# A change to a kernel

A Trainium2 kernel in raw Bass for eight cores. Each change is traced through the code before it is run; then its result is given, and at the end why.

## The inputs

From the reference program:

~~~python
D_MODEL = 1024
BATCH = 8
SEQ = 2048
DEPTH = 1
PLE_DIM = 256
D_FF = 2816
CONV_CH = 512
CONV_K = 3
SSM_WIDTH = 512
SSM_GROUP = 16
SSM_GROUPS = SSM_WIDTH // SSM_GROUP
SSM_STATE = 64
ALPHA = (2.0 * DEPTH) ** 0.25
BETA = (8.0 * DEPTH) ** -0.25
LN_EPS = 1e-5
IN_COLS = 3 * CONV_CH + SSM_WIDTH + 2 * D_MODEL
def setup_inputs(seed: int = 0) -> dict:
    key = jax.random.key(seed)
    ks = jax.random.split(key, 40)
    f32 = jnp.float32
    nrm = lambda k, shape, s: (jax.random.normal(k, shape, f32) * s)
    L = DEPTH
    def gain(k):
        return 1.0 + nrm(k, (L, D_MODEL), 0.01)
    def bias(k, n=D_MODEL):
        return nrm(k, (L, n), 0.01)
    n_idx = jnp.arange(SSM_STATE, dtype=f32)
    lam_re = -0.5 + nrm(ks[20], (L, SSM_GROUPS, SSM_STATE), 0.01)
    lam_im = math.pi * n_idx[None, None, :] + nrm(ks[21], (L, SSM_GROUPS, SSM_STATE), 0.01)
    log_step = jax.random.uniform(ks[22], (L, SSM_GROUPS), f32,
                                  math.log(0.001), math.log(0.1))
    return {
        "x": jax.random.normal(ks[0], (BATCH, SEQ, D_MODEL), f32),
        "p": jax.random.normal(ks[1], (DEPTH, BATCH, SEQ, PLE_DIM), f32),
        "ffn1_w_in": nrm(ks[2], (L, D_MODEL, 2 * D_FF), D_MODEL ** -0.5),
        "ffn1_w_out": nrm(ks[3], (L, D_FF, D_MODEL), BETA * D_FF ** -0.5),
        "ln1_g": gain(ks[4]),
        "ln1_b": bias(ks[5]),
        "mix_w_in": nrm(ks[6], (L, D_MODEL, IN_COLS), D_MODEL ** -0.5),
        "conv_w": nrm(ks[7], (L, CONV_K, CONV_CH), CONV_K ** -0.5),
        "conv_b": bias(ks[8], CONV_CH),
        "conv_w_out": nrm(ks[9], (L, CONV_CH, D_MODEL), BETA * CONV_CH ** -0.5),
        "ssm_lam_re": lam_re,
        "ssm_lam_im": lam_im,
        "ssm_log_step": log_step,
        "ssm_b_re": nrm(ks[23], (L, SSM_GROUPS, SSM_STATE, SSM_GROUP), (2.0 * SSM_GROUP) ** -0.5),
        "ssm_b_im": nrm(ks[24], (L, SSM_GROUPS, SSM_STATE, SSM_GROUP), (2.0 * SSM_GROUP) ** -0.5),
        "ssm_c_re": nrm(ks[25], (L, SSM_GROUPS, SSM_GROUP, SSM_STATE), (2.0 * SSM_STATE) ** -0.5),
        "ssm_c_im": nrm(ks[26], (L, SSM_GROUPS, SSM_GROUP, SSM_STATE), (2.0 * SSM_STATE) ** -0.5),
        "ssm_d": nrm(ks[27], (L, SSM_GROUPS, SSM_GROUP), 1.0),
        "ssm_w_glu": nrm(ks[28], (L, SSM_WIDTH, 2 * D_MODEL), BETA * SSM_WIDTH ** -0.5),
        "mix_w_out": nrm(ks[29], (L, D_MODEL, D_MODEL), BETA * D_MODEL ** -0.5),
        "ln2_g": gain(ks[10]),
        "ln2_b": bias(ks[11]),
        "ffn2_w_in": nrm(ks[12], (L, D_MODEL, 2 * D_FF), D_MODEL ** -0.5),
        "ffn2_w_out": nrm(ks[13], (L, D_FF, D_MODEL), BETA * D_FF ** -0.5),
        "ln3_g": gain(ks[14]),
        "ln3_b": bias(ks[15]),
        "ple_w_in": nrm(ks[16], (L, PLE_DIM, D_MODEL), BETA * PLE_DIM ** -0.5),
        "ple_w_gate": nrm(ks[17], (L, D_MODEL, D_MODEL), D_MODEL ** -0.5),
        "ln4_g": gain(ks[18]),
        "ln4_b": bias(ks[19]),
    }
~~~

## The kernel

This version passes the check below. Parts that the changes do not touch are left out, as marked.

~~~python
import math
from contextlib import ExitStack
import numpy as np
import concourse.bass as bass
import concourse.mybir as mybir
from concourse.bass_utils import run_bass_kernel_spmd
F32 = mybir.dt.float32
BF16 = mybir.dt.bfloat16
U8 = mybir.dt.uint8
AF = mybir.ActivationFunctionType
ALU = mybir.AluOpType
D = 1024
SEQ = 2048
DFF = 2816
NF = DFF // 128
NJ = NF // 2
PLE = 256
ALPHA = 2.0 ** 0.25
EPS = 1e-5
NCORES = 8
PT_AFTER = (32, 33, 34, 35)
CAST_AFTER = (33, 34, 35)
TP_AFTER = (37, 39, 41, 42)
PRE = 4
ROT_BEHIND = (1, 4, 6, 7)
CAST_BEHIND = {0: 3, 1: 4, 2: 5, 4: 6, 5: 7}
MERGE = [(ft, th) for ft in (2, 3, 0, 1, 4, 5, 6, 7) for th in range(2)]
MERGE_N = {u: i for i, u in enumerate(MERGE)}
WCH = [(0, 6), (6, 12), (12, 17), (17, 22)]
KB = 1024
def chunk_of(k):
    return [i for i, (a, b) in enumerate(WCH) if a <= k < b][0]
def mixer_order():
    def cc(ct):
        return [("cc", ct, th) for th in range(2)]
    def cb(ct):
        return [("cb", ct, th) for th in range(2)]
    def gx(ft):
        return [("gx", ft, th) for th in range(2)]
    def gc(ft):
        return [("gc", ft, th) for th in range(2)]
    def su(a, b):
        return [("su", s) for s in range(a, b)]
    def half(th):
        return [("cc", 0, th), ("cc", 1, th)]
# ... lines 46 to 50 left out
    for ft, th in MERGE:
        out += [("gs", ft, th), ("ga", ft, th)]
    return out
CCN = {k[1:]: i for i, k in enumerate([k for k in mixer_order() if k[0] == "cc"])}
def units(m, st):
    n = 4 + st
    return [(f, th) for th in range(2) for f in range(n)] + [(f, th) for f in range(n, NF) for th in range(2)]
UNITS = {(m, st): units(m, st) for m in range(2) for st in range(2)}
UN = {(m, st) + u: i for m, st in UNITS for i, u in enumerate(UNITS[m, st])}
def psum_order():
    out = []
    def unit(m, st, i):
        out.append(("f", m, st) + UNITS[m, st][i])
        if m == 0 and st == 0 and i in PT_AFTER:
            out.append(("pt", PT_AFTER.index(i)))
        if m == 0 and st == 0 and i in TP_AFTER:
            out.append(("tp", TP_AFTER.index(i)))
# ... lines 68 to 95 left out
PSN = {k: i for i, k in enumerate(psum_order())}
ONE_BANK = ("su", "cb", "ut", "st", "gx", "ga", "t")
def banks_of_uses():
    out, last, seen, b = {}, {}, [0] * 8, 0
    for k in psum_order():
        n = 1 if k[0] in ONE_BANK or k[0] == "gc" and k[2] < PRE else 2
        if b + n > 8:
            b = 0
        out[k] = (b, seen[b], [p for p in {last[i]: 0 for i in range(b, b + n) if i in last}])
        seen[b] += 1
        last.update((i, k) for i in range(b, b + n))
        b = (b + n) % 8
    return out
BANKS = banks_of_uses()
def weight_order():
    out = []
    for m in range(2):
        a, b, c = ((0, 1, 2), (1, 0, 2))[m]
        if m == 0:
            out += [(("f", 0, 0, j), j % 3) for j in range(NJ)]
        else:
            out += [(("f", 1, 0, j), (0, 3, 2, 1)[j] if j < 4 else (0, 2, 1)[(j - 4) % 3]) for j in range(NJ)]
        out += [(("cc", m, 0), c), (("su", m), a), (("cb", m), b), (("cc", m, 1), c)]
        out += [(("gc", m, 0), a), (("gc", m, 1), c), (("gc", m, 2), b), (("gc", m, 3), a)]
# ... lines 120 to 123 left out
WSLOT = dict(weight_order())
WKEYS = [k for k, _ in weight_order()]
WN = {k: [j for j in WKEYS if WSLOT[j] == WSLOT[k]].index(k) for k in WKEYS}
FWN = {k: [j for j in WKEYS if WSLOT[j] == WSLOT[k] and j[0] == "f"].index(k) for k in WKEYS if k[0] == "f"}
# ... lines 128 to 134 left out
    if key[0] == "cb":
        return ("cb", key[1], 3, 1)
    if key[0] == "gc":
        return ("gc", key[1], 2 * key[2] + 1, 1)
    if key[0] == "gs":
        return ("ga", key[1], 2 * key[2] + 1, 1)
    return ("pg", key[1], 7)
LN_SEQ = [{"o": (k[1], 2 * k[-2]), "mo": (k[1], 1), "pe": (k[1], 3)}[k[0]] + (k[-1],)
          for k in psum_order() if k[0] in ("o", "mo", "pe")]
LN_N = {k: i for i, k in enumerate(LN_SEQ)}
def tile_no(m, ln, s):
    return LN_N[m, ln, s]
def build_program():
    nc = bass.Bass("TRN2", target_bir_lowering=False)
    es = ExitStack()
    def din(name, shape):
        return nc.dram_tensor(name, list(shape), F32, kind="ExternalInput").ap()
    x_d = din("x", (SEQ, D))
    xt_d = din("x_t", (2, 2, 128, 4096))
    pt_d = din("p_t", (2, 128, 2048))
    wi_d = [din("ffn%d_w_in" % i, (NJ, 128, 4096)) for i in (1, 2)]
    wo_d = [din("ffn%d_w_out" % i, (128, NF, D)) for i in (1, 2)]
    lng_d = [din("ln%d_g" % i, (1, D)) for i in range(1, 5)]
    lnb_d = [din("ln%d_b" % i, (1, D)) for i in range(1, 5)]
    mcc_d = din("mix_w_cc_ch", (2, 128, 4096))
# ... lines 160 to 170 left out
    cs_d = nc.dram_tensor("phasors", [128, 2, 16, 128], F32).ap()
    out_d = nc.dram_tensor("out", [SEQ, D], F32, kind="ExternalOutput").ap()
    OFF = {}
    cur = 0
    for name, nbytes in (("X", 32 * KB), ("XT", 16 * KB), ("GB", 8 * KB), ("R1", 44 * KB), ("R2", 44 * KB),
                         ("R3", 24 * KB), ("S5C", 24 * KB), ("MISC", 16000)):
        OFF[name] = cur
        cur += nbytes
    arena = es.enter_context(nc.sbuf_tensor("arena", [128, cur], U8))
    def view(off, dtype, shape):
        n = 1
        for s in shape:
            n *= s
        a = arena[:, off:off + n * (4 if dtype == F32 else 2)].bitcast(dtype)
        if len(shape) == 1:
            return a
        names = " ".join("d%d" % i for i in range(len(shape)))
        kw = {"d%d" % i: shape[i] for i in range(len(shape) - 1)}
        return a.rearrange("p (%s) -> p %s" % (names, names), **kw)
    mo = OFF["MISC"]
    def misc(shape, dtype=F32):
        nonlocal mo
        n = 1
        for s in shape:
            n *= s
        v = view(mo, dtype, shape)
        mo = (mo + n * (4 if dtype == F32 else 2) + 63) // 64 * 64
        return v
    R1o, R2o = OFF["R1"], OFF["R2"]
    X = view(OFF["X"], F32, [8, 1024])
    XT = view(OFF["XT"], BF16, [8, 1024])
    GB = view(OFF["GB"], F32, [2, 1024])
    H = view(R1o, BF16, [NF, 1024])
    WOUT = view(R2o, BF16, [NF, 1024])
    WS = [view(OFF["R3"] + 8 * KB * i, BF16, [4096]) for i in range(3)] + [view(R2o + 36 * KB, BF16, [4096])]
    WS8 = [w.rearrange("p (k c) -> p k c", k=8) for w in WS]
    TOEP = view(OFF["S5C"], BF16, [32, 128])
    PT = view(OFF["S5C"] + 8 * KB, BF16, [32, 2, 64])
    QB = view(OFF["S5C"] + 16 * KB, BF16, [16, 2, 128])
    CSP = view(OFF["S5C"], F32, [2, 16, 129])
    IDF = misc([128])
    IDB = misc([128], BF16)
    XBo = mo
    MASK4 = misc([512])
    PWR = misc([2, 16, 8])
    mo = max(mo, XBo + 4 * KB)
    XB = [view(XBo + 2 * KB * i, BF16, [1024]) for i in range(2)]
    CW = misc([4, 4])
    VH = misc([2, 4, 2])
    SC = misc([16, 2])
    RHO = misc([16])
    P128 = misc([2, 16])
    CT = misc([2, 16, 2])
    DSK = misc([32])
    LNS = [misc([6]) for _ in range(2)]
    HALFPI = misc([1])
    ZZ1o = mo
    SM = misc([22, 16])
    PW = misc([2, 16, 9])
    mo = ZZ1o + 4160
    TO = mo
    TMPA = [misc([512]) for _ in range(2)]
# ... lines 233 to 235 left out
    MHALF = misc([1])
    ZEROS = misc([128], BF16)
    assert mo <= OFF["MISC"] + 16000
    GBs = view(OFF["GB"], F32, [6, 16, 16])
    PN = view(OFF["X"], F32, [16, 2, 128])
    QN = view(OFF["X"] + 16 * KB, F32, [16, 2, 128])
    PNB = view(OFF["X"] + 16 * KB, BF16, [16, 2, 128])
    TMASK = view(OFF["X"] + 24 * KB, F32, [2, 4, 128])
    TA = view(R2o, F32, [16, 128])
    (LR, LI, LS, DT, AA, TH, MAG, ZR, ZI, T1, T2, T3, T4,
     AR, DEN, WR, WI, ER, NI, IR, II) = [SM[:, i, :] for i in range(21)]
    CS = view(R1o, F32, [2, 16, 128])
    SU4 = view(R1o + 16 * KB, BF16, [32, 8, 16])
    UT = view(R1o + 24 * KB, BF16, [32, 128])
    V = view(R1o + 32 * KB, F32, [16, 2, 128])
    TR = [view(R1o + 48 * KB + 4 * KB * i, F32, [4, 2, 128]) for i in range(2)]
    SBF = view(R1o + 56 * KB, BF16, [16, 2, 128])
    CBZ = view(R1o + 64 * KB, BF16, [4, 1024])
    VV = [view(R1o + 72 * KB + 5 * KB * i, F32, [10, 128]) for i in range(2)]
    ZZ = [view(R1o + 82 * KB, F32, [8, 128]), view(ZZ1o, F32, [8, 128])]
    M1 = [view(o, F32, [1024]) for o in [R1o + 16 * KB, R1o + 20 * KB, OFF["GB"], OFF["GB"] + 4 * KB] +
          [R1o + 72 * KB + 4 * KB * i for i in range(4)]]
    WMO = view(R1o, BF16, [8, 1024])
    MT = [view(R1o + 24 * KB + 4 * KB * i, F32, [2, 512]) for i in range(2)]
    MG = view(R1o + 32 * KB, BF16, [8, 1024])
    STM = view(R1o + 48 * KB, BF16, [8, 512])
    ST_ = view(R1o + 56 * KB, BF16, [4, 1024])
    HF = view(R1o, F32, [NF, 512])
    WPI, PTT = [H[:, 6:22, 128 * i:128 * i + 128].rearrange("p (k a) c -> p k a c", k=2) for i in range(2)]
    GB4 = [HF[:, 6:22, 64 * i:64 * i + 64] for i in (2, 3)]
    EEp = [view(ZZ1o, F32, [16, 64]), HF[:, 6:22, 256:320]]
    T0 = view(TO, F32, [1024])
    JUNK = view(ZZ1o, BF16, [1024])
    T_LN = [[T0, T0], [view(R1o + o * KB, F32, [1024]) for o in (16, 20)], [T0, T0]]
    PSALL = es.enter_context(nc.psum_tensor("psall", [128, 4096], F32))
    def bank(key, h=0):
        b = BANKS[key][0] + h
        return PSALL[:, 512 * b:512 * b + 512]
    def pair(key):
        b = BANKS[key][0]
        return PSALL[:, 512 * b:512 * b + 1024]
    def sem(name):
        return es.enter_context(nc.semaphore(name))
    s_full = sem("psum_full")
    s_free = [sem("psum_free%d" % i) for i in range(8)]
    s_x = [sem("x_loaded%d" % i) for i in range(8)]
    s_out = [sem("out_stored%d" % i) for i in range(8)]
    s_gb = sem("gb_loaded")
    s_gb4 = sem("gb4_loaded")
    s_p = sem("p_loaded")
    s_wpi = sem("ple_w_in_loaded")
    s_xt = [sem("xt_loaded%d" % i) for i in range(2)]
    s_xt_k = sem("xt_second_half_loaded")
    s_last = sem("last_half_tile_done")
    s_ws = [sem("weights%d" % i) for i in range(4)]
    s_wb = [sem("second_weights%d" % i) for i in range(4)]
    s_wo = [sem("wout%d" % i) for i in range(4)]
    s_wmo = sem("wmo")
    s_par = sem("lam_loaded")
    s_bc = sem("bc_loaded")
    s_cs = [sem("phasors_stored"), sem("phasors_loaded")]
    s_pw = sem("scratch_free")
    s_const = sem("constants")
    s_idf = sem("masks")
    s_v = sem("dve_steps")
    s_a = sem("act_steps")
    s_sq = sem("square_done")
    s_var = sem("variance_done")
    s_z4 = sem("ple_sum_done")
    s_rstd = sem("rstd_done")
    s_vs = sem("mixer_variance_scaled")
    s_y = sem("ln_done")
    s_xb = sem("xb_cast")
    s_ptan = sem("pro_act")
    s_ptdv = sem("pro_dve")
    s_tm = sem("mixer_tmp")
    s_sbf = sem("sbf_done")
    s_silu = sem("silu_done")
    s_sig = sem("sigmoid_done")
    s_conv = sem("conv_done")
    s_z0 = sem("conv_first_term")
    def full(eng, key):
        eng.wait_ge(s_full, PSN[key] + 1)
    def free(ins, key):
        ins.then_inc(s_free[BANKS[key][0]], 1)
    def wait_freed(eng, key):
        eng.wait_ge(s_free[BANKS[key][0]], BANKS[key][1] + 1)
    x_v = x_d.rearrange("(m c s) d -> m c s d", m=2, s=8)
    o_v = out_d.rearrange("(m c s) d -> m c s d", m=2, s=8)
    def sp_program(sp):
# ... lines 326 to 332 left out
        for m in range(2):
            for ln in range(3):
# ... lines 335 to 341 left out
                elif ln == 2:
                    sp.wait_ge(s_y, tile_no(m, 1, 7) + 1)
                elif m == 1:
                    sp.wait_ge(s_y, tile_no(0, 2, 7) + 1)
                else:
                    sp.wait_ge(s_ptdv, 2)
# ... lines 348 to 364 left out
            for s in range(8):
                a = 0
                if m == 1 and s == 7:
                    a = 512
                    sp.wait_ge(s_last, 1)
                    sp.dma_start(out=o_v[m, :, s, 0:a], in_=X[:, s, 0:a]).then_inc(s_out[s], 16)
                sp.wait_ge(s_y, tile_no(m, 3, s) + 1)
                sp.dma_start(out=o_v[m, :, s, a:1024], in_=X[:, s, a:1024]).then_inc(s_out[s], 16)
        for s in range(8):
            sp.wait_ge(s_out[s], 32 if s < 7 else 48)
    def pool_program(pool):
        def load_f(m, st, j, halves=(0, 1)):
            key = ("f", m, st, j)
            i, n = WSLOT[key], WN[key]
            if n > 0:
                full(pool, last_use_of_weights([k for k in WKEYS if WSLOT[k] == i][n - 1]))
            for h in halves:
                pool.dma_start(out=WS[i][:, 2048 * h:2048 * h + 2048],
                               in_=wi_d[st][j][:, 2048 * h:2048 * h + 2048]).then_inc((s_ws, s_wb)[h][i], 16)
        def load(key, src):
            i, n = WSLOT[key], WN[key]
            if n > 0:
                full(pool, last_use_of_weights([k for k in WKEYS if WSLOT[k] == i][n - 1]))
            n = 3072 if key[0] == "gc" else 4096
            pool.dma_start(out=WS[i][:, 0:n], in_=src).then_inc(s_ws[i], 16)
        def load_wout(st, ci):
            a, b = WCH[ci]
            pool.dma_start(out=WOUT[:, a:b, :], in_=wo_d[st][:, a:b, :]).then_inc(s_wo[ci], 16)
        def load_xt(m, th, a=0, b=512):
            pool.dma_start(out=XT[:, :, th * 512 + a:th * 512 + b],
                           in_=xt_d[m, th].rearrange("p (k c) -> p k c", k=8)[:, :, a:b]).then_inc(s_xt[th], 16)
        def rstd(m, ln, s):
            n = tile_no(m, ln, s)
            st = LNS[n % 2]
            pool.wait_ge(s_var, n + 1)
            if ln == 1:
                pool.tensor_scalar(st[:, 3:4], st[:, 3:4], 1.0 / 1024, 16 * EPS, ALU.mult, ALU.add).then_inc(s_vs, 1)
                pool.wait_ge(s_vs, 8 * m + s + 1)
            pool.tensor_tensor(st[:, 5:6], st[:, 3:4], MHALF, ALU.pow).then_inc(s_rstd, 1)
        load_f(0, 0, 0, (0,))
        for h, s_half in enumerate((s_xt[0], s_xt_k)):
            pool.dma_start(out=XT[:, 4 * h:4 * h + 4, 0:512],
                           in_=xt_d[0, 0].rearrange("p (k c) -> p k c", k=8)[:, 4 * h:4 * h + 4, :]).then_inc(s_half, 16)
        load_f(0, 0, 0, (1,))
        load_f(0, 0, 1)
        load_xt(0, 1)
        load_f(0, 0, 2)
        pool.wait_ge(s_const, 1)
        pool.affine_select(out=IDF, in_=IDF, pattern=[[-1, 128]], compare_op=ALU.is_equal, fill=0.0,
                           base=0, channel_multiplier=1).then_inc(s_idf, 1)
        mk = MASK4.rearrange("p (a b c) -> p a b c", a=4, b=8)
        pool.affine_select(out=mk, in_=mk, pattern=[[0, 4], [16, 8], [0, 16]], compare_op=ALU.is_ge,
                           fill=0.0, base=15, channel_multiplier=-1).then_inc(s_idf, 1)
        for m in range(2):
            for st in range(2):
                for j in range(NJ):
                    ahead = 4 if m == 1 and st == 0 else 3
                    if j + ahead < NJ:
                        load_f(m, st, j + ahead)
                    if j % 2 == 0 and j < 8:
                        if j == 0 and st == 0 and m == 1:
                            full(pool, ("o", 0, 1, 7))
                        if j == 6 and st == 0 and m == 1:
                            full(pool, last_use_of_weights(("f", 1, 0, 1)))
                        if j == 0 and st == 1:
                            full(pool, ("mo", m, 7))
                        ci = j // 2 if m + st > 0 else (1, 2, 3, 0)[j // 2]
                        if m + st == 0 and ci == 0:
                            pool.wait_ge(s_ptdv, 2)
                        load_wout(st, ci)
                if st == 0:
# ... lines 436 to 444 left out
                    load(("gs", m, 0), mgs_d[0])
                    pool.wait_ge(s_sbf, 4 * m + 4)
                    pool.dma_start(out=WMO, in_=mwo_d).then_inc(s_wmo, 16)
                    load(("gs", m, 2), mgs_d[2])
                    load(("gs", m, 3), mgs_d[3])
# ... lines 450 to 457 left out
            for _, ln, s in [k for k in LN_SEQ if k[0] == m and k[1] >= 2]:
                if ln == 2 and s == 0:
                    full(pool, ("o", m, 1, 0))
                    pool.dma_start(out=WPI, in_=pwi_d.rearrange("p (k a c) -> p k a c", k=2, a=8)).then_inc(s_wpi, 16)
                if ln == 2 and s == 1:
                    full(pool, ("o", m, 1, 1))
                    pool.dma_start(out=PTT, in_=pt_d[m].rearrange("p (k a c) -> p k a c", k=2, a=8)).then_inc(s_p, 16)
                if m == 0 and ln == 2 and s == 7:
                    full(pool, ("o", 0, 1, 7))
# ... lines 467 to 479 left out
    def pe_program(pe):
        order = iter(psum_order())
        def take(key):
            assert next(order) == key, key
            for p in BANKS[key][2]:
                wait_freed(pe, p)
        def weights(key):
            i = WSLOT[key]
            pe.wait_ge(s_ws[i], 16 * (WN[key] + 1))
            return i
        def transposes(m, ln, s):
            key = ("t", m, ln, s)
            pe.wait_ge(s_xb, 24 * m + 8 * (ln - 1) + s + 1)
            take(key)
            psb = bank(key).bitcast(BF16)
            for k in range(8):
                ins = pe.transpose(psb[:, k * 128:(k + 1) * 128], XB[s % 2][:, k * 128:(k + 1) * 128], IDB)
            ins.then_inc(s_full, 1)
        def ffn_unit(m, st, f, th):
            key = ("f", m, st, f, th)
            wkey = ("f", m, st, f // 2)
            w = WS[weights(wkey)][:, 2048 * (f % 2):2048 * (f % 2) + 2048].rearrange("p (k c) -> p k c", k=8)
            if f % 2 == 1:
                pe.wait_ge(s_wb[WSLOT[wkey]], 16 * (FWN[wkey] + 1))
            if f == 0 and st == 0:
                pe.wait_ge(s_xt[th], 16 * (m + 1) + 16 * m * th)
            if f == 0 and st == 1:
                for i in range(4):
                    wait_freed(pe, ("t", m, 2, 4 * th + i))
            take(key)
            for h in range(2):
                for k in range(8):
                    if (m, st, f, th, h, k) == (0, 0, 0, 0, 0, 4):
                        pe.wait_ge(s_xt_k, 16)
                    ins = pe.matmul(bank(key, h), lhsT=w[:, k, 128 * h:128 * h + 128], rhs=XT[:, k, th * 512:(th + 1) * 512],
                                    start=k == 0, stop=k == 7)
            ins.then_inc(s_full, 1)
        def ffn_out(m, st, s):
            key = ("o", m, st, s)
            take(key)
            for h in range(2):
                for k in range(NF):
                    if s % 4 == 0 and h == 0:
                        wait_freed(pe, ("f", m, st, k, s // 4))
                    if s == 0 and h == 0 and k in (0, 6, 12, 17):
                        pe.wait_ge(s_wo[chunk_of(k)], 16 * (2 * m + st + 1))
                    ins = pe.matmul(bank(key, h), lhsT=H[:, k, s * 128:(s + 1) * 128],
                                    rhs=WOUT[:, k, h * 512:(h + 1) * 512], start=k == 0, stop=k == NF - 1)
            ins.then_inc(s_full, 1)
        def tables_pt(q):
            if q == 0:
                pe.wait_ge(s_ptdv, 1)
                pe.wait_ge(s_idf, 2)
                pe.wait_ge(s_const, 2)
            take(("pt", q))
            for i in range(8):
                gp, ri = 4 * q + i // 2, i % 2
                ins = pe.transpose(pair(("pt", q))[:, i * 128:(i + 1) * 128], PN[:, gp, ri, :], IDF)
            ins.then_inc(s_full, 1)
        def tables_tp(q):
            if q == 0:
                pe.wait_ge(s_ptan, 5)
            take(("tp", q))
            for par in range(2):
                sl = slice(par * 64, (par + 1) * 64)
                for gpl in range(4):
                    gp = 4 * q + gpl
                    for ri in range(2):
                        ins = pe.matmul(bank(("tp", q), par)[:, gpl * 128:(gpl + 1) * 128], lhsT=PNB[sl, gp, ri, :],
                                        rhs=QB[sl, gp, ri, :], start=ri == 0, stop=ri == 1)
            ins.then_inc(s_full, 1)
# ... lines 551 to 673 left out
        def mix_out(m, s):
            key = ("mo", m, s)
            if s == 0:
                pe.wait_ge(s_wmo, 16 * (m + 1))
            if s % 4 == 0:
                pe.wait_ge(s_tm, 16 * m + 15 + s // 4)
            take(key)
            for h in range(2):
                for k in range(8):
                    ins = pe.matmul(bank(key, h), lhsT=MG[:, k, s * 128:(s + 1) * 128],
                                    rhs=WMO[:, k, h * 512:(h + 1) * 512], start=k == 0, stop=k == 7)
            ins.then_inc(s_full, 1)
        def gate(m, s):
            key = ("pg", m, s)
            sl = [weights(("pg", m, 0)), weights(("pg", m, 1))]
            wait_freed(pe, ("t", m, 3, s))
            take(key)
            for hf in range(2):
                for k in range(8):
                    ins = pe.matmul(bank(key, hf), lhsT=XT[:, k, s * 128:(s + 1) * 128],
                                    rhs=WS8[sl[hf]][:, k, :], start=k == 0, stop=k == 7)
            ins.then_inc(s_full, 1)
        def embed(m, s):
            key = ("pe", m, s)
            if s == 0:
                pe.wait_ge(s_p, 16 * (m + 1))
                pe.wait_ge(s_wpi, 16 * (m + 1))
            take(key)
            for hf in range(2):
                for kt in range(2):
                    ins = pe.matmul(bank(key, hf).rearrange("p (a c) -> p a c", a=4), lhsT=PTT[:, kt, s, :],
                                    rhs=WPI[:, kt, 4 * hf:4 * hf + 4, :], start=kt == 0, stop=kt == 1)
            ins.then_inc(s_full, 1)
        for key in psum_order():
# ... lines 708 to 722 left out
            elif kind == "pe":
                embed(*key[1:])
            else:
                mixer_use(key[1], (kind,) + key[2:])
    def act_program(act):
        def evac_t(m, ln, s):
            key = ("t", m, ln, s)
            full(act, key)
            free(act.activation(out=XT[:, :, s * 128:(s + 1) * 128],
                                in_=bank(key).bitcast(BF16).rearrange("p (a b) -> p a b", a=8), func=AF.Copy), key)
        def square(m, l, s, src_key):
            n = tile_no(m, l, s)
            if src_key is None:
                act.wait_ge(s_z4, 8 * m + s + 1)
            else:
                wait_freed(act, src_key)
            if s >= 2 and l in (0, 2):
                full(act, ("t", m, l + 1, s - 2))
            x, unused = X[:, s, :], JUNK if l == 1 else XB[s % 2]
            if l == 3:
                x, unused = x.rearrange("p (a b) -> p a b", a=16), EEp[s % 2]
            act.activation(out=unused, in_=x, func=AF.Square, accum_out=LNS[n % 2][:, 4:5]).then_inc(s_sq, 1)
        def cast(m, l, s):
            n = tile_no(m, l, s)
            act.wait_ge(s_y, n + 1)
            act.activation(out=XB[s % 2], in_=X[:, s, :], func=AF.Copy).then_inc(s_xb, 1)
        def tables_pt(q):
            key = ("pt", q)
            full(act, key)
            if q == 0:
                act.wait_ge(s_cs[0], 16)
            for i in range(4):
                gp = 4 * q + i
                ins = act.activation(out=PT[:, 2 * gp:2 * gp + 2, :, :],
                                     in_=pair(key)[:, i * 256:(i + 1) * 256].rearrange(
                                         "p (ri par n) -> p par ri n", ri=2, par=2), func=AF.Copy)
            free(ins, key)
        def tables_cast(i):
            if i < 2:
                act.wait_ge(s_ptdv, 2)
                act.activation(out=QB[:, 8 * i:8 * i + 8], in_=QN[:, 8 * i:8 * i + 8], func=AF.Copy).then_inc(s_ptan, 1)
            else:
                act.wait_ge(s_ptan, 4)
                for h in range(2):
                    ins = act.activation(out=PNB[:, 8 * h:8 * h + 8], in_=PN[:, 8 * h:8 * h + 8], func=AF.Copy)
                ins.then_inc(s_ptan, 1)
        def ffn_unit(m, st, f, th):
            u = UN[m, st, f, th]
            if m == 0 and st == 0 and u == 1:
                act.wait_ge(s_par, 16)
                act.activation(out=DT, in_=LS, func=AF.Exp).then_inc(s_ptan, 1)
            if m == 0 and st == 0 and u == 2:
                act.wait_ge(s_v, 2)
                act.activation(out=MAG, in_=AA, func=AF.Exp)
                act.activation(out=RHO, in_=AA, func=AF.Exp, scale=8.0)
                act.activation(out=ER, in_=AA, func=AF.Exp, scale=-8.0)
                act.activation(out=ZI, in_=TH, func=AF.Sin, scale=1.0 / 32)
                act.activation(out=ZR, in_=TH, func=AF.Sin, scale=1.0 / 32, bias=HALFPI).then_inc(s_ptan, 1)
            key = ("f", m, st, f, th)
            full(act, key)
            if u >= 2:
                wait_freed(act, ("f", m, st) + UNITS[m, st][u - 2])
            act.activation(out=TMPA[u % 2], in_=bank(key, 0), func=AF.Silu).then_inc(s_silu, 1)
            if m == 0 and st == 0 and u in CAST_AFTER:
                tables_cast(CAST_AFTER.index(u))
        def mixer_use(m, key):
# ... lines 789 to 795 left out
            elif kind == "cc":
                ct, th = key[1:]
                full(act, full_key)
                if ct >= 1:
                    wait_freed(act, ("cc", m, ct - 1, th))
                act.activation(out=TMPA[th], in_=b1, func=AF.Copy).then_inc(s_silu, 1)
                if th == 1:
                    wait_freed(act, ("cc", m, ct, 0))
# ... lines 804 to 812 left out
                    if m == 0:
                        act.activation(out=VH[:, 1, ct, :], in_=v[:, 8:10, 127], func=AF.Copy).then_inc(s_a, 1)
                        act.wait_ge(s_a, ct + 1)
                    act.activation(out=ZZ[ct % 2], in_=v[:, 2:10, :], func=AF.Identity,
                                   bias=CW[:, ct, 3:4], scale=CW[:, ct, 2:3]).then_inc(s_z0, 1)
            elif kind == "ut":
                q = key[1]
# ... lines 820 to 829 left out
            elif kind == "gc" and key[1] >= PRE:
                ft, th = key[1:]
                full(act, full_key)
                wait_freed(act, ("cc", m, 3, th) if ft == PRE else ("gc", m, ft - 1, th))
                act.activation(out=TMPA[th], in_=b0, func=AF.Tanh, scale=0.5).then_inc(s_sig, 1)
            elif kind == "y":
                q = key[1]
# ... lines 837 to 857 left out
        def gate(m, s):
            key = ("pg", m, s)
            full(act, key)
            if s >= 2:
                act.wait_ge(s_z4, 8 * m + s - 1)
                act.wait_ge(s_sq, tile_no(m, 3, s - 2) + 1)
            free(act.activation(out=EEp[s % 2], in_=pair(key).rearrange("p (a b) -> p a b", a=16), func=AF.Sigmoid), key)
        act.wait_ge(s_const, 2)
        for key in psum_order():
# ... lines 867 to 876 left out
            elif kind == "t":
                m, ln, s = key[1:]
                evac_t(m, ln, s)
                if ln == 2:
                    if s < 4:
                        square(m, 1, s + 3, ("mo", m, s + 3))
                    if s < 6:
                        cast(m, 1, s + 2)
                elif s < (2 if ln == 3 else 7):
                    cast(m, ln - 1, s + 1)
                elif ln == 3 and s == 7:
                    square(m, 3, 5, None)
                    gate(m, 6)
            elif kind == "mo":
                m, s = key[1:]
                if s < 3 or s == 7:
                    square(m, 1, s, key)
                if s in (1, 2):
                    cast(m, 1, s - 1)
            elif kind == "pg":
                m, s = key[1:]
                if s != 6:
                    gate(m, s)
                if s in CAST_BEHIND:
                    cast(m, 2, CAST_BEHIND[s])
            elif kind == "pe" and key[2] != 5:
                square(key[1], 3, key[2], None)
            elif kind != "tp":
                mixer_use(key[1], (kind,) + key[2:])
    def dve_program(dve):
        nv = 0
        def chain(ins):
            nonlocal nv
            ins.then_inc(s_v, 1)
            nv += 1
            dve.wait_ge(s_v, nv)
        def tt(o, a, b, op):
            chain(dve.tensor_tensor(o, a, b, op))
        def ts(o, a, s1, s2, op0, op1=None):
            if s2 is None:
                chain(dve.tensor_scalar(o, a, s1, None, op0))
            else:
                chain(dve.tensor_scalar(o, a, s1, s2, op0, op1))
        def cp(o, a):
            chain(dve.tensor_copy(o, a))
        def ln_sum(m, l, s, src, src_key, scal, eps, before=None):
            n = tile_no(m, l, s)
            st = LNS[n % 2]
            x = X[:, s, :]
            if l == 3:
                x = x.rearrange("p (a b) -> p a b", a=16)
            gain, t = (GB[:, 0, :], T_LN[l][s % 2]) if l < 3 else (GB4[0], x)
            if l == 0:
                dve.wait_ge(s_x[s], 16 * (m + 1))
            if src_key is not None:
                full(dve, src_key)
            ins = dve.scalar_tensor_tensor(out=x, in0=x, scalar=scal, in1=src, op0=ALU.mult,
                                           op1=ALU.add, accum_out=st[:, 0:1])
            if src_key is None:
                ins.then_inc(s_z4, 1)
                dve.wait_ge(s_z4, 8 * m + s + 1)
            else:
                free(ins, src_key)
                wait_freed(dve, src_key)
            ts(st[:, 1:2], st[:, 0:1], -1.0 / 1024, None, ALU.mult)
            if l != 1:
                chain(dve.scalar_tensor_tensor(out=st[:, 2:3], in0=st[:, 1:2], scalar=st[:, 1:2], in1=eps, op0=ALU.mult,
                                               op1=ALU.subtract))
            def variance():
                dve.wait_ge(s_sq, n + 1)
                if l == 1:
                    dve.scalar_tensor_tensor(out=st[:, 3:4], in0=st[:, 1:2], scalar=st[:, 0:1], in1=st[:, 4:5],
                                             op0=ALU.mult, op1=ALU.add).then_inc(s_var, 1)
                    return
                dve.scalar_tensor_tensor(out=st[:, 3:4], in0=st[:, 4:5], scalar=1.0 / 1024, in1=st[:, 2:3],
                                         op0=ALU.mult, op1=ALU.subtract).then_inc(s_var, 1)
            if before is not None:
                ln_out(*before)
            if l in (1, 3):
                variance()
            if s == 0 and l < 3:
                dve.wait_ge(s_gb, 32 * (3 * m + l + 1))
            elif s == 0:
                dve.wait_ge(s_gb4, 32 * (m + 1))
            chain(dve.scalar_tensor_tensor(out=t, in0=x, scalar=st[:, 1:2], in1=gain, op0=ALU.add, op1=ALU.mult))
            if l in (0, 2):
                variance()
        def ln_out(m, l, s):
            n = tile_no(m, l, s)
            dve.wait_ge(s_rstd, n + 1)
            x = X[:, s, :]
            if l == 3:
                x = x.rearrange("p (a b) -> p a b", a=16)
            bias, t = (GB[:, 1, :], T_LN[l][s % 2]) if l < 3 else (GB4[1], x)
            if (m, l, s) == (1, 3, 7):
                dve.scalar_tensor_tensor(out=x[:, 0:8], in0=t[:, 0:8], scalar=LNS[n % 2][:, 5:6], in1=bias[:, 0:8],
                                         op0=ALU.mult, op1=ALU.add).then_inc(s_last, 1)
                x, t, bias = x[:, 8:16], t[:, 8:16], bias[:, 8:16]
            dve.scalar_tensor_tensor(out=x, in0=t, scalar=LNS[n % 2][:, 5:6], in1=bias,
                                     op0=ALU.mult, op1=ALU.add).then_inc(s_y, 1)
        def prologue():
            dve.wait_ge(s_ptan, 1)
# ... lines 979 to 982 left out
            def square(n):
                for _ in range(n):
                    tt(T1, ZR, ZR, ALU.mult)
                    tt(T2, ZI, ZI, ALU.mult)
                    tt(T3, ZR, ZI, ALU.mult)
                    tt(ZR, T1, T2, ALU.subtract)
                    ts(ZI, T3, 2.0, None, ALU.mult)
            def unit_length():
                tt(T1, ZR, ZR, ALU.mult)
                tt(T2, ZI, ZI, ALU.mult)
                tt(T1, T1, T2, ALU.add)
                ts(T1, T1, -0.5, 1.5, ALU.mult, ALU.add)
                tt(ZR, ZR, T1, ALU.mult)
                tt(ZI, ZI, T1, ALU.mult)
            def cmul(orr, oi, ar, ai, br, bi, t1, t2):
                tt(orr, ar, br, ALU.mult)
                tt(t1, ai, bi, ALU.mult)
                tt(orr, orr, t1, ALU.subtract)
                tt(oi, ar, bi, ALU.mult)
                tt(t2, ai, br, ALU.mult)
                tt(oi, oi, t2, ALU.add)
            def doubling(tab, n, t):
                br = tab[:, 0, :, n:n + 1].broadcast_to([128, 16, n])
                bi = tab[:, 1, :, n:n + 1].broadcast_to([128, 16, n])
                cmul(tab[:, 0, :, n + 1:2 * n + 1], tab[:, 1, :, n + 1:2 * n + 1],
                     tab[:, 0, :, 1:n + 1], tab[:, 1, :, 1:n + 1], br, bi, t, t)
# ... lines 1009 to 1065 left out
            def wide(x):
                return x.unsqueeze(2).broadcast_to([128, 16, 16])
# ... lines 1068 to 1071 left out
            def v4(ap):
                return ap.rearrange("p g (s j) -> p g s j", s=8)
            def pw_b(pw, ri):
                return pw[:, ri, :, :].unsqueeze(3).broadcast_to([128, 16, 8, 16])
            def bc_b(x):
                return x.unsqueeze(2).broadcast_to([128, 16, 8, 16])
# ... lines 1078 to 1080 left out
            PWQ = PW[:, :, :, 1:9]
# ... lines 1082 to 1090 left out
            yield
            dve.tensor_tensor(PNi, PNi, TA4, ALU.add).then_inc(s_ptdv, 1)
            dve.wait_ge(s_ptdv, 1)
            yield
# ... lines 1095 to 1108 left out
        def tables_tp(q):
            key = ("tp", q)
            full(dve, key)
            msk = MASK4.rearrange("p (a b) -> p a b", a=4).unsqueeze(1).broadcast_to([128, 2, 4, 128])
            tt(TMASK, pair(key).rearrange("p (a b c) -> p a b c", a=2, b=4), msk, ALU.mult)
            for gpl in range(4):
                for par in range(2):
                    g = 2 * (4 * q + gpl) + par
                    ins = dve.scalar_tensor_tensor(out=TOEP[:, g, :], in0=IDF, scalar=DSK[:, g:g + 1],
                                                   in1=TMASK[:, par, gpl, :], op0=ALU.mult, op1=ALU.add)
            free(ins, key)
            wait_freed(dve, key)
        steps = prologue()
        def ffn_unit(m, st, f, th):
            u = UN[m, st, f, th]
            key = ("f", m, st, f, th)
            full(dve, key)
            dve.wait_ge(s_silu, (2 * m + st) * 44 + 8 * (m + st) + u + 1)
            free(dve.tensor_tensor(H[:, f, th * 512:(th + 1) * 512], TMPA[u % 2], bank(key, 1), ALU.mult), key)
            if m == 0 and st == 0:
                next(steps, None)
                if u == PT_AFTER[0]:
                    assert next(steps, "end") == "end"
# ... lines 1132 to 1150 left out
        def rotate_out(m, q):
            g4 = slice(4 * q, 4 * q + 4)
            cr = CS[:, 0, g4, 1:128].unsqueeze(2).broadcast_to([128, 4, 2, 127])
            ci = CS[:, 1, g4, 1:128].unsqueeze(2).broadcast_to([128, 4, 2, 127])
            v = V[:, g4, :, 0:127]
            t0, t1 = [t[:, :, :, 0:127] for t in (TR if q < 3 else (V[:, 0:4], V[:, 4:8]))]
            tt(t0, v, cr, ALU.mult)
            tt(t1, v, ci, ALU.mult)
            cp(SBF[:, g4, :, 0], SC[:, g4, :])
            tt(SBF[:, g4, 0, 1:128], t0[:, :, 0, :], t1[:, :, 1, :], ALU.subtract)
            dve.tensor_tensor(SBF[:, g4, 1, 1:128], t0[:, :, 1, :], t1[:, :, 0, :], ALU.add).then_inc(s_sbf, 1)
            dve.wait_ge(s_sbf, 4 * m + q + 1)
        def carry(m):
            last = V[:, :, :, 127]
            tt(CT[:, 0], last, P128[:, 0, :].unsqueeze(2).broadcast_to([128, 16, 2]), ALU.mult)
            tt(CT[:, 1], last, P128[:, 1, :].unsqueeze(2).broadcast_to([128, 16, 2]), ALU.mult)
            tt(SC[:, :, 0], CT[:, 0, :, 0], CT[:, 1, :, 1], ALU.subtract)
            tt(SC[:, :, 1], CT[:, 0, :, 1], CT[:, 1, :, 0], ALU.add)
        def conv(m, ct):
            v, z = VV[ct % 2], ZZ[ct % 2]
            for th in range(2):
                wait_freed(dve, ("cc", m, ct, th))
            dve.wait_ge(s_z0, 4 * m + ct + 1)
            for r, k in ((1, 1), (0, 0)):
                chain(dve.scalar_tensor_tensor(out=z, in0=v[:, r:r + 8, :], scalar=CW[:, ct, k:k + 1], in1=z,
                                               op0=ALU.mult, op1=ALU.add))
        def mixer_use(m, key):
            kind, full_key = key[0], (key[0], m) + key[1:]
            b0 = bank(full_key, 0)
            b1 = bank(full_key, 1) if kind not in ONE_BANK and not (kind == "gc" and key[1] < PRE) else b0
            if kind == "cc":
                ct, th = key[1:]
                full(dve, full_key)
                dve.wait_ge(s_silu, (2 * m + 1) * 44 + 8 * m + CCN[ct, th] + 1)
                free(dve.tensor_tensor(VV[ct % 2][:, 2 + 4 * th:6 + 4 * th, :], b0.rearrange("p (a b) -> p a b", a=4),
                                       TMPA[th].rearrange("p (a b) -> p a b", a=4), ALU.mult), full_key)
            elif kind == "e":
                rotate_in(m, key[1])
            elif kind == "cb":
                ct, th = key[1:]
                if ct == 0 and th == 0:
                    conv(m, 0)
                full(dve, full_key)
                free(dve.tensor_tensor(CBZ[:, ct, th * 512:(th + 1) * 512], b0,
                                       ZZ[ct % 2][:, 4 * th:4 * th + 4, :].rearrange("p a b -> p (a b)"), ALU.mult), full_key)
                if th == 1 and ct < 3:
                    conv(m, ct + 1)
            elif kind == "gc":
                ft, th = key[1:]
                full(dve, full_key)
                o = M1[ft][:, th * 512:(th + 1) * 512]
                if ft < PRE:
                    wait_freed(dve, ("gx", m, ft, th))
                    a = o
                else:
                    dve.wait_ge(s_sig, 8 * m + 2 * (ft - PRE) + th + 1)
                    a = TMPA[th]
                free(dve.scalar_tensor_tensor(out=o, in0=a, scalar=1.0, in1=b1, op0=ALU.add, op1=ALU.mult), full_key)
                if th == 1 and ft in ROT_BEHIND:
                    rotate_out(m, ROT_BEHIND.index(ft))
                if th == 1 and ft == 3 and m == 0:
                    carry(m)
            elif kind == "st" and key[1] % 2 == 1:
                full(dve, full_key)
                if key[1] == 1:
                    full(dve, ("y", m, 3))
                free(dve.tensor_copy(ST_[:, key[1], :], b0.bitcast(BF16)), full_key)
            elif kind == "ga":
                ft, th = key[1:]
                t2, t3 = MT[MERGE_N[ft, th] % 2][:, 0, :], MT[MERGE_N[ft, th] % 2][:, 1, :]
                wait_freed(dve, ("gs", m, ft, th))
                full(dve, full_key)
                free(dve.scalar_tensor_tensor(out=t3, in0=t3, scalar=1.0, in1=b0, op0=ALU.add, op1=ALU.mult), full_key)
                wait_freed(dve, full_key)
                chain(dve.scalar_tensor_tensor(out=t2, in0=t2, scalar=1.0, in1=t3, op0=ALU.add, op1=ALU.mult))
                m1 = M1[ft][:, th * 512:(th + 1) * 512]
                wait_freed(dve, ("gc", m, ft, th))
                dve.scalar_tensor_tensor(out=MG[:, ft, th * 512:(th + 1) * 512], in0=m1, scalar=2.0, in1=t2,
                                         op0=ALU.mult, op1=ALU.add).then_inc(s_tm, 1)
        def embed(m, s, before):
            key = ("pe", m, s)
            full(dve, key)
            wait_freed(dve, ("pg", m, s))
            free(dve.tensor_tensor(EEp[s % 2], pair(key).rearrange("p (a b) -> p a b", a=16), EEp[s % 2], ALU.mult), key)
            wait_freed(dve, key)
            ln_sum(m, 3, s, EEp[s % 2], None, ALPHA, EPS1, before)
# ... lines 1237 to 1249 left out
        for key in psum_order():
# ... lines 1251 to 1281 left out
_NC_CACHE = {}
def kernel(**inputs):
# ... lines 1284 to 1288 left out
    def rows(a):
        return a.reshape(-1, 128, a.shape[1]).transpose(1, 0, 2)
    def flat(a, lead):
        return np.ascontiguousarray(a).reshape(a.shape[:lead] + (-1,))
    def by_state(a):
        return a.reshape((16, 2, 64) + a.shape[2:]).transpose((1, 2, 0) + tuple(range(3, a.ndim + 1))).reshape(
            (128, 16) + a.shape[2:])
# ... lines 1296 to 1307 left out
    def per_ft(parts, q):
        return np.concatenate([flat(a[:, :, c0 + 128 * ft:c0 + 128 * ft + 128], 1) for ft in (2 * q, 2 * q + 1)
                               for a, c0 in parts], axis=1)
# ... lines 1311 to 1319 left out
    shared["ssm_d"] = np.ascontiguousarray(np.tile(f["ssm_d"].T, (8, 1)))
# ... lines 1321 to 1334 left out
~~~

## The check

Each version is built for the chip and then run in the instruction-level simulator with its race detector on. The run must end, and the outputs must be finite and agree with the reference within bounds. A version can fail by a data race, a semaphore race, a deadlock, NaN or inf, wrong values, a read of memory that it has not written, or a refusal by the build. The simulator fills memory that was never written with NaN and refuses most reads of bytes that still belong to an earlier tile.

## Change 1, to the kernel above

~~~diff
--- before.py
+++ after.py
@@ -144,6 +144,7 @@
 LN_N = {k: i for i, k in enumerate(LN_SEQ)}
 def tile_no(m, ln, s):
     return LN_N[m, ln, s]
+SHARED_ENDS = [(1, 3, 5), (1, 3, 6)]
 def build_program():
     nc = bass.Bass("TRN2", target_bir_lowering=False)
     es = ExitStack()
@@ -285,7 +286,7 @@
     s_p = sem("p_loaded")
     s_wpi = sem("ple_w_in_loaded")
     s_xt = [sem("xt_loaded%d" % i) for i in range(2)]
-    s_xt_k = sem("xt_second_half_loaded")
+    s_xt_k = [sem("xt_second_half_loaded%d" % i) for i in range(2)]
     s_last = sem("last_half_tile_done")
     s_ws = [sem("weights%d" % i) for i in range(4)]
     s_wb = [sem("second_weights%d" % i) for i in range(4)]
@@ -303,6 +304,8 @@
     s_var = sem("variance_done")
     s_z4 = sem("ple_sum_done")
     s_rstd = sem("rstd_done")
+    s_t = sem("product_for_shared_end")
+    s_tr = sem("shared_end_scaled")
     s_vs = sem("mixer_variance_scaled")
     s_y = sem("ln_done")
     s_xb = sem("xb_cast")
@@ -401,13 +404,19 @@
                 pool.tensor_scalar(st[:, 3:4], st[:, 3:4], 1.0 / 1024, 16 * EPS, ALU.mult, ALU.add).then_inc(s_vs, 1)
                 pool.wait_ge(s_vs, 8 * m + s + 1)
             pool.tensor_tensor(st[:, 5:6], st[:, 3:4], MHALF, ALU.pow).then_inc(s_rstd, 1)
+            if (m, ln, s) in SHARED_ENDS:
+                pool.wait_ge(s_tr, SHARED_ENDS.index((m, ln, s)) + 1)
+                x = X[:, s, :].rearrange("p (a b) -> p a b", a=16)
+                pool.tensor_tensor(x, x, GB4[1], ALU.add).then_inc(s_y, 1)
         load_f(0, 0, 0, (0,))
-        for h, s_half in enumerate((s_xt[0], s_xt_k)):
+        for h, s_half in enumerate((s_xt[0], s_xt_k[0])):
             pool.dma_start(out=XT[:, 4 * h:4 * h + 4, 0:512],
                            in_=xt_d[0, 0].rearrange("p (k c) -> p k c", k=8)[:, 4 * h:4 * h + 4, :]).then_inc(s_half, 16)
         load_f(0, 0, 0, (1,))
         load_f(0, 0, 1)
-        load_xt(0, 1)
+        for h, s_half in enumerate((s_xt[1], s_xt_k[1])):
+            pool.dma_start(out=XT[:, 4 * h:4 * h + 4, 512:1024],
+                           in_=xt_d[0, 1].rearrange("p (k c) -> p k c", k=8)[:, 4 * h:4 * h + 4, :]).then_inc(s_half, 16)
         load_f(0, 0, 2)
         pool.wait_ge(s_const, 1)
         pool.affine_select(out=IDF, in_=IDF, pattern=[[-1, 128]], compare_op=ALU.is_equal, fill=0.0,
@@ -507,12 +516,14 @@
                 for i in range(4):
                     wait_freed(pe, ("t", m, 2, 4 * th + i))
             take(key)
-            for h in range(2):
-                for k in range(8):
-                    if (m, st, f, th, h, k) == (0, 0, 0, 0, 0, 4):
-                        pe.wait_ge(s_xt_k, 16)
-                    ins = pe.matmul(bank(key, h), lhsT=w[:, k, 128 * h:128 * h + 128], rhs=XT[:, k, th * 512:(th + 1) * 512],
-                                    start=k == 0, stop=k == 7)
+            hk = [(h, k) for h in range(2) for k in range(8)]
+            if (m, st, f) == (0, 0, 0):
+                hk.sort(key=lambda i: i[1] // 4)
+            for h, k in hk:
+                if (m, st, f, h, k) == (0, 0, 0, 0, 4):
+                    pe.wait_ge(s_xt_k[th], 16)
+                ins = pe.matmul(bank(key, h), lhsT=w[:, k, 128 * h:128 * h + 128], rhs=XT[:, k, th * 512:(th + 1) * 512],
+                                start=k == 0, stop=k == 7)
             ins.then_inc(s_full, 1)
         def ffn_out(m, st, s):
             key = ("o", m, st, s)
@@ -742,6 +753,11 @@
             if l == 3:
                 x, unused = x.rearrange("p (a b) -> p a b", a=16), EEp[s % 2]
             act.activation(out=unused, in_=x, func=AF.Square, accum_out=LNS[n % 2][:, 4:5]).then_inc(s_sq, 1)
+        def end_scaled(m, l, s):
+            n = tile_no(m, l, s)
+            act.wait_ge(s_t, SHARED_ENDS.index((m, l, s)) + 1)
+            act.wait_ge(s_rstd, n + 1)
+            act.activation(out=X[:, s, :], in_=X[:, s, :], func=AF.Identity, scale=LNS[n % 2][:, 5:6]).then_inc(s_tr, 1)
         def cast(m, l, s):
             n = tile_no(m, l, s)
             act.wait_ge(s_y, n + 1)
@@ -899,7 +915,11 @@
                     gate(m, s)
                 if s in CAST_BEHIND:
                     cast(m, 2, CAST_BEHIND[s])
+                if (m, s) == (1, 7):
+                    end_scaled(1, 3, 6)
             elif kind == "pe" and key[2] != 5:
+                if key[1:] == (1, 6):
+                    end_scaled(1, 3, 5)
                 square(key[1], 3, key[2], None)
             elif kind != "tp":
                 mixer_use(key[1], (kind,) + key[2:])
@@ -958,10 +978,16 @@
                 dve.wait_ge(s_gb, 32 * (3 * m + l + 1))
             elif s == 0:
                 dve.wait_ge(s_gb4, 32 * (m + 1))
-            chain(dve.scalar_tensor_tensor(out=t, in0=x, scalar=st[:, 1:2], in1=gain, op0=ALU.add, op1=ALU.mult))
+            ins = dve.scalar_tensor_tensor(out=t, in0=x, scalar=st[:, 1:2], in1=gain, op0=ALU.add, op1=ALU.mult)
+            if (m, l, s) in SHARED_ENDS:
+                ins.then_inc(s_t, 1)
+            else:
+                chain(ins)
             if l in (0, 2):
                 variance()
         def ln_out(m, l, s):
+            if (m, l, s) in SHARED_ENDS:
+                return
             n = tile_no(m, l, s)
             dve.wait_ge(s_rstd, n + 1)
             x = X[:, s, :]
~~~

### Trace

1. The hunks, in order.
- `SHARED_ENDS` names tiles (1,3,5) and (1,3,6).
- `s_xt_k` becomes two semaphores; `s_t` and `s_tr` are new.
- Pool `rstd` gains, for those tiles, a wait on `s_tr` and an in-place add of `GB4[1]` into `X[:, s, :]` that increments `s_y`.
- The XT load for m=0, th=1 becomes two DMAs on `s_xt[1]` and `s_xt_k[1]`.
- PE `ffn_unit` reorders the 16 matmuls of units (0,0,0,th) and waits on `s_xt_k[th]`.
- ACT gains `end_scaled`, called at "pe" (1,6) before `square` and at "pg" (1,7) after `gate`.
- DVE `ln_sum` increments `s_t` instead of chaining; `ln_out` returns at once for those tiles.

2. XT load. h=0 writes `XT[:, 0:4, 512:1024]`, h=1 writes `XT[:, 4:8, 512:1024]`: together the old destination, with matching source shapes [128,4,512]. The issuer is still Pool, which the Trainium skill requires for a casting DMA. `s_xt[1]` still receives exactly 16 from m=0. PE waits for `16 * (m + 1) + 16 * m * th`: 16 at m=0, and 48 at m=1, th=1. The m=0 contribution is unchanged, so 48 still demands the same m=1 loads.

3. Does any reader of k 4..7, th=1 run before `s_xt_k[1]`? `units(0,0)` gives f=0..3 at th=0, then f=0..3 at th=1, so (0,0,0,1) is the first reader. The sorted order is (0,0..3), (1,0..3), (0,4..7), (1,4..7). The wait stands at h=0, k=4, before the first matmul on k≥4. Later units follow on the same PE queue. Closed for both th values, each semaphore having one increment of 16.

4. Accumulation is now open in two groups at once: h=0 starts, then h=1 starts, then h=0 resumes. Does the second start clear the first's bits? `bank(key, h)` is `BANKS[key][0] + h`; "f" is not in `ONE_BANK`, so it has two banks. The Trainium skill's PSUM page limits the clearing to the 2 KiB bank written. Each bank still sees k=0..7 in order, start at 0 and stop at 7. The last of the sixteen is (1,7), which carries `s_full`; PE matmuls complete in program order, so bank 0 is complete then too.

5. Tile 5 by hand. DVE sums into x and increments `s_z4`; ACT squares; `variance()` waits for `s_sq`, then increments `s_var`; then DVE writes `t`, which is x itself for l=3, and increments `s_t` to 1. Pool waits for `s_var`, writes `st[:, 5:6]` and increments `s_rstd`, and only then waits for `s_tr` 1. ACT waits for `s_t` 1 and `s_rstd` n+1, scales x in place and increments `s_tr`. Pool adds the bias and increments `s_y`. SP stores after `s_y`. Each writer of X is followed by a wait of the next. Arithmetic: ((x − mean)·gain)·rstd + bias, as before.

6. Deadlock on ACT? `end_scaled(1,3,5)` needs square(5), which the "t" branch with s==7 issues just before `gate(m, 6)`. It sits before square(6), but needs nothing from tile 6, provided "pe" 6 comes after that "t" branch. `end_scaled(1,3,6)` needs `s_t` 2, hence DVE `variance()` of tile 6, hence square(6) issued at "pe" 6. If "pg" 7 came before "pe" 6, ACT would wait on its own later instruction.

7. The psum_order lines that decide this are left out. Printed evidence: the deferred pair is `square(m, 3, 5, None)` then `gate(m, 6)`, which fits the natural order pe 5, pg 6, t 7, and by the same pattern pe 6, pg 7, pe 7. That is consistent with the placement, though it does not prove it.

8. The early return removes DVE's wait on `s_rstd` for tiles 5 and 6. What did that wait guard? Slot `LNS[n % 2]` is reused two tiles on, so variance(7) writes `st[:, 3:4]`, which Pool's pow for tile 5 read, if the numbers are consecutive. variance(7) waits for square(7), on ACT behind `end_scaled(1,3,5)`, which waited for `s_rstd` of tile 5. Ordered. Pool's own later write of `st[:, 5:6]` follows its wait on `s_tr`, so ACT has read the scale by then. For tile 6 no tile two numbers on remains.

9. The removed chain wait. `nv` and `s_v` both skip the same instruction, so counts agree. After `t` of tile 5, DVE goes on to tile 6: different X row, other LNS slot. No DVE instruction reads X row 5 afterwards. `st[:, 1:2]`, which `t` reads, is rewritten only for tile 7, after tile 6's chains on the strict-FIFO DVE queue.

10. `s_y` now has two producers. Can a wait be met by the wrong increment? Given that DVE calls `ln_out` for tile 4 before it reaches `t` of tile 5 (the DVE calling lines are left out), DVE's increment for tile 4 comes ahead of `t` and `s_t` on DVE; Pool's increment for 5 follows through ACT. Tiles 5 and 6 are both Pool, in order. Tile 7's DVE increment waits for `s_rstd` of 7, whose pow is on Pool after the add of tile 6. The skill's GPSIMD page says successive Pool instructions are no barrier between cores, but each core finishes its share in turn, so pow(7) complete on all eight means the add is complete on all eight. The increments are totally ordered.

11. The same cross-core warning for data: Pool's add reads x and `GB4[1]`, both on the core's own partitions, and x was written by ACT behind `s_tr`.

12. `GB4[1]` on Pool: who orders its DMA? DVE waits for `s_gb4` 64 at s=0 of ln 3, before `s_t`; that reaches Pool through ACT. Shape is [128,16,64] against x viewed as 16×64. Pool touches SBUF only. ACT's Identity takes a [128,1] fp32 scale, a form `ZZ` already uses with `CW`; no PSUM rule applies.

13. SP's last tile waits for `s_last` and then `s_y`; `ln_out(1,3,7)` is untouched. Three more semaphores stay under the 256 on the core, of which some are reserved.

14. No fault follows from the printed lines. The riskiest access is Pool's bias add in X, closed by `pool.wait_ge(s_tr, ...)`, and the reuse of LNS behind the removed wait, closed by square(7) standing after `end_scaled`. The remaining doubt is the unseen order of pe 6 and pg 7. The forecast is a pass.

Verdict before the run: it passes the check (chance of passing: 86 in 100).

### Result

The version passed the check. It also gave the right result on a Trainium2 chip.

## Why change 1 passed

A near version failed with a semaphore race:

~~~text
SemaphoreRace: PE (I-555) waits for semaphore $131 xt_second_half_loaded >= 16, which can be met by Pool (I-152) (incremented it to 16) and also by Pool (I-157) (incremented it to 32): on hardware the wait may pass after either.
~~~

From that version to this one:

~~~diff
--- before.py
+++ after.py
@@ -287,5 +287,5 @@
     s_wpi = sem("ple_w_in_loaded")
     s_xt = [sem("xt_loaded%d" % i) for i in range(2)]
-    s_xt_k = sem("xt_second_half_loaded")
+    s_xt_k = [sem("xt_second_half_loaded%d" % i) for i in range(2)]
     s_last = sem("last_half_tile_done")
     s_ws = [sem("weights%d" % i) for i in range(4)]
@@ -410,10 +410,10 @@
                 pool.tensor_tensor(x, x, GB4[1], ALU.add).then_inc(s_y, 1)
         load_f(0, 0, 0, (0,))
-        for h, s_half in enumerate((s_xt[0], s_xt_k)):
+        for h, s_half in enumerate((s_xt[0], s_xt_k[0])):
             pool.dma_start(out=XT[:, 4 * h:4 * h + 4, 0:512],
                            in_=xt_d[0, 0].rearrange("p (k c) -> p k c", k=8)[:, 4 * h:4 * h + 4, :]).then_inc(s_half, 16)
         load_f(0, 0, 0, (1,))
         load_f(0, 0, 1)
-        for h, s_half in enumerate((s_xt[1], s_xt_k)):
+        for h, s_half in enumerate((s_xt[1], s_xt_k[1])):
             pool.dma_start(out=XT[:, 4 * h:4 * h + 4, 512:1024],
                            in_=xt_d[0, 1].rearrange("p (k c) -> p k c", k=8)[:, 4 * h:4 * h + 4, :]).then_inc(s_half, 16)
@@ -522,5 +522,5 @@
             for h, k in hk:
                 if (m, st, f, h, k) == (0, 0, 0, 0, 4):
-                    pe.wait_ge(s_xt_k, 16 * th + 16)
+                    pe.wait_ge(s_xt_k[th], 16)
                 ins = pe.matmul(bank(key, h), lhsT=w[:, k, 128 * h:128 * h + 128], rhs=XT[:, k, th * 512:(th + 1) * 512],
                                 start=k == 0, stop=k == 7)
~~~

The place most easily broken is the wait for the second half of `XT`. Change 1 splits the th=1 load as well, so there are now two Pool DMAs, one per th, whose completion PE awaits only at k=4. Each second half has its own semaphore: `s_xt_k[0]` and `s_xt_k[1]` receive one increment of 16 each, and PE waits with `pe.wait_ge(s_xt_k[th], 16)` before its first matmul on k=4. Only one DMA can meet each wait.

The near version kept one `s_xt_k` for both DMAs and waited for `16 * th + 16`. The message says that PE's wait for 16 can be met by Pool I-152, which brought the count to 16, and also by Pool I-157, which brought it to 32. Nothing makes the second DMA's increments wait for the first's. The Trainium skill's DMA page states the rule: a semaphore counts up to 16 engines that finish independently, so with two DMAs in flight on one semaphore the later one's early increments can fill the count before the earlier one has landed; one semaphore is needed per in-flight slot. In the original kernel `s_xt_k` had a single producer.

The reordered matmuls hold because h=0 and h=1 are separate banks, each starting at k=0 and stopping at k=7.

The trace in hindsight. The forecast was right. Steps 2 and 3 decided it: one increment of 16 per semaphore, and the wait before the first k≥4 matmul. Step 3 named the single increment without saying that sharing one semaphore would race.



Steps 6 and 7 rested on the order in `psum_order`, left out; step 10 rested on the unseen calls of `ln_out`. The pass settles in the simulator that no deadlock follows, and the reported chip run gave the right result.

To carry over. When one load is split into several DMAs that may be in flight together, check that each DMA whose completion is waited for separately has its own semaphore, and that the wait stands before the first read of its bytes.
